# A change to a kernel

A Trainium2 kernel in raw Bass. Each change is traced through the code before it is run; then its result is given, and at the end why.

## The inputs

From the reference program:

~~~python
D_MODEL = 1024
BATCH = 1
SEQ = 1024
DEPTH = 1
DEC_BATCH = 8
DEC_SEQ = 4
PAST_LEN = 4096
PAGE_SIZE = 128
D_CONV = D_MODEL // 2
CONV_WIDTH = 3
N_HEADS = 8
HEAD_DIM = 64
D_ATTN = N_HEADS * HEAD_DIM
Q_BLOCK = 128
FORGET_BIAS_INIT = 3.0
N_MEM = 256
N_XHEADS = 4
XHEAD_DIM = 128
D_XATTN = N_XHEADS * XHEAD_DIM
N_GROUPS = 4
EXPERTS_PER_GROUP = 8
N_EXPERTS = N_GROUPS * EXPERTS_PER_GROUP
TOP_K = 2
D_EXPERT = D_MODEL // 2
ROW_BLOCK = 128
D_IN = 3 * D_CONV + 3 * D_ATTN + N_HEADS + 2 * D_MODEL
RMS_EPS = 1e-6
kernel_name = 'hybrid_conv_fox_hmoe_step'
~~~

The reference program's inputs, by name, type and shape:

~~~text
x_prompt: float32 [1, 1024, 1024]
x_sample: float32 [8, 4, 1024]
cache_k: float32 [1, 320, 128, 8, 64]
cache_v: float32 [1, 320, 128, 8, 64]
cache_logf: float32 [1, 320, 128, 8]
cache_mem_k: float32 [1, 8, 256, 4, 128]
cache_mem_v: float32 [1, 8, 256, 4, 128]
state_conv: float32 [1, 8, 2, 512]
page_table: int32 [8, 32]
mem_prompt: float32 [1, 256, 1024]
norm_mix: float32 [1, 1024]
w_in: float32 [1, 1024, 5128]
b_forget: float32 [1, 8]
conv_w: float32 [1, 3, 512]
conv_b: float32 [1, 512]
w_up_conv: float32 [1, 512, 1024]
w_up_attn: float32 [1, 512, 1024]
w_mix_out: float32 [1, 1024, 1024]
norm_xattn: float32 [1, 1024]
norm_mem: float32 [1, 1024]
w_xq: float32 [1, 1024, 512]
w_xk: float32 [1, 1024, 512]
w_xv: float32 [1, 1024, 512]
w_xo: float32 [1, 512, 1024]
norm_ffn: float32 [1, 1024]
w_router_group: float32 [1, 1024, 4]
w_router_expert: float32 [1, 4, 1024, 8]
w_expert_gate: float32 [1, 32, 1024, 512]
w_expert_up: float32 [1, 32, 1024, 512]
w_expert_down: float32 [1, 32, 512, 1024]
norm_final: float32 [1024]
~~~

## The kernel

This version passes the check below. Parts that the changes do not touch are left out, as marked.

~~~python
from contextlib import ExitStack
import numpy as np
import concourse.bass as bass
from concourse import mybir
F32 = mybir.dt.float32
F32R = mybir.dt.float32r
BF16 = mybir.dt.bfloat16
I32 = mybir.dt.int32
U32 = mybir.dt.uint32
ALU = mybir.AluOpType
ACT = mybir.ActivationFunctionType
AX = mybir.AxisListType.X
ds = bass.ds
P = 128
D = 1024
KD = D // P
SEQ = 1024
DB, DS = 8, 4
NS = DB * DS
NT = SEQ + NS
PT = SEQ // P
TILES = PT + 1
DC = D // 2
KC = DC // P
H, HD = 8, 64
DA = H * HD
QH = DS * H
PAST, PAGE = 4096, 128
PAGES = PAST // PAGE
NMEM = 256
XH, XD = 4, 128
NG, EG = 4, 8
NE = NG * EG
# ... lines 34 to 41 left out
NEG = -1e30
COLS = 3
NC_ = NT // COLS
HALO = 2
UW = HALO + SEQ + DB * (HALO + DS)
O_CB, O_CC, O_CX, O_Q, O_K, O_V = (n * 512 for n in range(6))
# ... lines 48 to 54 stand in the diff
    return slice(n * NC_, (n + 1) * NC_)
C_ID, C_CAUSAL, C_BEFORE, C_PAGES, C_MASK = 0, P, 2 * P, 3 * P, 4 * P
C_DIAG = C_MASK + DB * NS
C_SAME = C_DIAG + DA
C_GRP = C_SAME + P
C_IOTA = C_GRP + NE
C_TOK = C_IOTA + BLK
CW = C_TOK + TILES
# ... lines 63 to 81 left out
class Results:
    def __init__(self, full, by_act, by_dve):
        self.full, self.by = full, {"act": by_act, "dve": by_dve}
        self.order, self.index, self.count = [], {}, {"act": 0, "dve": 0}
        self.where, self.before, self.latest, self.turn = [], [], {}, {}
    def add(self, reader, *tag, banks=tuple(range(8))):
        self.count[reader] += 1
        self.index[tag] = len(self.order)
        self.turn[banks] = self.turn.get(banks, -1) + 1
        place = banks[self.turn[banks] % len(banks)]
        self.where.append(place)
        self.before.append(self.latest.get(place))
        self.latest[place] = len(self.order)
        self.order.append((reader, self.count[reader]))
    def bank(self, *tag):
        return self.where[self.index[tag]]
    def pe_free(self, pe, *tag):
        e = self.before[self.index[tag]]
        if e is not None:
            reader, n = self.order[e]
            pe.wait_ge(self.by[reader], n)
    def made(self, eng, *tag):
        eng.wait_ge(self.full, self.index[tag] + 1)
    def read(self, eng, *tag):
        reader, n = self.order[self.index[tag]]
        eng.wait_ge(self.by[reader], n)
def build_program(nc, t):
    ctx = ExitStack()
    with ctx:
# ... lines 111 to 116 left out
        def at(name, shape, offset, dt=F32):
            return nc.alloc_sbuf_tensor_at(name, shape, dt, offset=offset).ap()
# ... lines 119 to 125 left out
        consts = new("consts", [P, CW])
# ... lines 127 to 141 left out
        a_mem = area(2 * XH * NMEM * 4)
# ... lines 143 to 147 left out
        xnT = at("xnT", [P, KD, NT], a_norm)
        a_ring = area(2 * KD * 512 * 4)
        ring = [at(f"ring{s}", [P, KD, 512], a_ring + s * KD * 512 * 4) for s in range(2)]
# ... lines 151 to 154 left out
        cyT = at("cyT", [P, KC, NT], a_o)
        oT = at("oT", [P, KC, NT], a_u)
        resid = at("resid", [P, TILES, D], a_v)
        a_qk = area(2 * KC * NT * 4)
        qT = at("qT", [P, KC, NT], a_qk)
        kT = at("kT", [P, KC, NT], a_qk + KC * NT * 4)
        uT = at("uT", [P, KC, UW], a_qk)
        mixT = at("mixT", [P, KD, NT], a_qk)
        w = top[0]
        xs = [at(f"xs{p}", [P, D], w + p * 4096) for p in range(2)]
        xf = xs + [at(f"xf{p}", [P, D], w + p * 4096) for p in (3, 4)]
        junk = at("junk", [P, D], w + 2 * 4096)
        xm = xs + [at(f"xm{p}", [P, D], a_o + 4096 + p * 4096) for p in range(2)]
        mem = at("mem", [P, 2, D], w + 3 * 4096)
# ... lines 169 to 171 left out
        halo = at("halo", [2 * DB, DC], a_qk + 17216)
        tailT = at("tailT", [P, KC, 2 + 2 * DB], a_qk + 17216 + 2048)
# ... lines 174 to 177 left out
        def bank(n):
            return ps[n // 2][:, (n % 2) * 512:(n % 2) * 512 + 512]
# ... lines 180 to 186 left out
        after = at("after", [P, 2, H, PAGE], w + 5 * 4096)
# ... lines 188 to 191 left out
        SU = PAGES // 4
# ... lines 193 to 210 left out
        sums = at("sums", [P, DB, 3], w3_ + 5024)
        a_s = a_u + KC * NT * 4
        negmax, total, share, part = (at(n, [P, DB], a_s + x * 32)
# ... lines 214 to 218 left out
        pick = at("pick", [P, DB, QH], a_gain + 2048)
# ... lines 220 to 222 left out
        HK, HT, QT = KD // 2, NT // 2, NT // 4
        diff3, sum2 = (at(n, [P, HK, HT], a_v + x * HK * HT * 4) for x, n in enumerate(("diff3", "sum2")))
        diff4 = at("diff4", [P, HK, HT], w)
        gate = [at(f"gate{m}", [P, QT], w + HK * HT * 4 + m * QT * 4) for m in range(4)]
        kept1 = at("kept1", [P, QT], w + HK * HT * 4 + 4 * QT * 4)
# ... lines 228 to 233 stand in the diff
        col_sum = [at(f"col_sum{x}", [P, HK, 512], a_norm + x * 8192) for x in range(3)]
        xa = [at(f"xa{p}", [P, D], w + 8192 + p * 4096) for p in range(4)]
# ... lines 236 to 258 left out
        t4 = [at(f"t4_{n}", [P, TILES, NG], small + n * 160) for n in range(3)]
        t1 = at("t1", [P, 24, TILES], small + 512)
        cnt = at("cnt", [P, 4, NE], small + 1376)
        hot = at("hot", [P, TILES, NE], small + 1888, BF16)
        beforeb = at("beforeb", [P, P], small + 2464, BF16)
        onesb = at("onesb", [P, P], small + 2720, BF16)
# ... lines 265 to 271 stand in the diff
        bcmp = at("bcmp", [1, MAXX, NE], a_x + 5440, BF16)
        bsum = at("bsum", [1, MAXX], a_x + 6880)
# ... lines 274 to 314 left out
        mem_in = sem("mem_in")
# ... lines 316 to 318 left out
        tail_got, abs_ready, ln_ready, lf_ready, neg_ready = (
            sem(n) for n in ("tail_got", "abs_ready", "ln_ready", "lf_ready", "neg_ready"))
# ... lines 321 to 328 left out
        xn_in = [sem(f"xn_in{n}") for n in range(COLS)]
# ... lines 330 to 332 left out
        nd_in, v_stored, v_used = sem("nd_in"), sem("v_stored"), sem("v_used")
        s_max, s_exp = sem("s_max"), sem("s_exp")
        side_ready = sem("side_ready")
        Q_READY, SNEW_READY, SPREAD_READY, SHARE_IN, PART_READY, PICK_READY = range(1, 7)
        upw_in, mixed = [sem(f"upw_in{p}") for p in range(2)], sem("mixed")
        diffs_ready, wsum_ready, gate_ready = sem("diffs_ready"), sem("wsum_ready"), sem("gate_ready")
# ... lines 339 to 366 left out
        R = Results(sem("result_full"), sem("read_by_act"), sem("read_by_dve"))
        FN = [(f, n) for f in range(KC) for n in range(COLS)]
# ... lines 369 to 392 left out
        UNITS = [(hp, i) for hp in range(H // 2) for i in (0, 7, 1, 6, 2, 5, 3, 4)]
        NU, NSU = len(UNITS), DB * SU
# ... lines 395 to 413 left out
        for n in range(NSU + LAG):
# ... lines 415 to 442 left out
            if n >= LAG and (n - LAG) % SU == SU - 1:
                R.add("dve", "so", (n - LAG) // SU, banks=(6,))
# ... lines 445 to 465 stand in the diff
                R.add("act", name, i)
        FQ = [(f, q) for f in range(KD) for q in range(2)]
# ... lines 468 to 521 left out
        for e in range(LAST):
# ... lines 523 to 529 left out
            if e + 1 < LAST:
                R.add("act", "xt_e", e + 1, banks=(2,))
# ... lines 532 to 539 stand in the diff
                self.squared = sem(name + "_squared")
                self.mean = sem(name + "_mean")
                self.root = sem(name + "_root")
                self.scaled = sem(name + "_scaled")
            def act_stats(self, act, src, wait_src, between=None):
                for k, (i0, i1) in enumerate(self.parts):
                    for i in range(i0, i1):
                        r = self.rows(i)
# ... lines 548 to 554 stand in the diff
                    if between and k:
                        for i in range(*self.parts[k - 1]):
                            between(i)
            def dve_scale(self, dve, src, gain_load, free=None, between=None):
                free = free or (lambda i: R.made(dve, self.name, i, 1))
                for k, (i0, i1) in enumerate(self.parts):
                    stat = self.stat[:, i0:i1]
                    dve.wait_ge(self.squared, i1)
                    nc.vector.tensor_scalar(stat, stat, 1.0 / D, EPS, ALU.mult, ALU.add).then_inc(self.mean, 1)
                    dve.wait_ge(self.root, k + 1)
                    nc.vector.reciprocal(stat, stat)
                    dve.drain()
                    dve.wait_ge(gain_in, 16 * gain_load)
                    for i in range(i0, i1):
                        r = self.rows(i)
                        if i >= len(self.bufs):
                            free(i - len(self.bufs))
                        nc.vector.scalar_tensor_tensor(self.bufs[i % len(self.bufs)][0:r, :], src(i)[0:r, :], self.stat[0:r, i:i + 1],
                                                       gain[0:r, :], ALU.mult, ALU.mult).then_inc(self.scaled, 1)
                        if between and i:
                            between(i - 1)
                dve.drain()
                dve.sem_inc(gain_used, 1)
# ... lines 578 to 588 left out
            def act_copy(self, act, dst):
                for i in range(self.n):
                    r = self.rows(i)
                    for half in range(2):
                        R.made(act, self.name, i, half)
# ... lines 594 to 600 stand in the diff
                self.name, self.order, self.parts, self.stat = name, order, parts, ss[:, slot, :]
                self.squared, self.mean, self.root, self.scaled = (sem(name + x) for x in ("_squared", "_mean", "_root", "_scaled"))
# ... lines 603 to 609 left out
            def act_root(self, act, k):
                part = self.stat[:, self.parts[k][0]:self.parts[k][1]]
                act.wait_ge(self.mean, k + 1)
                nc.scalar.activation(part, part, ACT.Sqrt).then_inc(self.root, 1)
            def act_copy(self, act, dst, x):
                i = self.order[x]
                r = rows_of(i)
                for half in range(2):
                    R.made(act, self.name, i, half)
                    piece = bank(R.bank(self.name, i, half)).rearrange("p (c x) -> p c x", c=4)[:, :, 0:r]
                    nc.scalar.activation(dst[:, half * 4:half * 4 + 4, i * P:i * P + r], piece, ACT.Copy).then_inc(R.by["act"], 1)
            def dve_root(self, dve, k):
                part = self.stat[:, self.parts[k][0]:self.parts[k][1]]
                dve.wait_ge(self.squared, self.parts[k][1])
                nc.vector.tensor_scalar(part, part, 1.0 / D, EPS, ALU.mult, ALU.add).then_inc(self.mean, 1)
# ... lines 625 to 627 left out
            def dve_scale(self, dve, x):
                i = self.order[x]
                r = rows_of(i)
                if x >= 4:
                    R.made(dve, self.name, self.order[x - 4], 1)
                nc.vector.scalar_tensor_tensor(self.bufs[x % 4][0:r, :], resid[0:r, i, :], self.stat[0:r, x:x + 1], gain[0:r, :],
                                               ALU.mult, ALU.mult).then_inc(self.scaled, 1)
# ... lines 635 to 650 left out
        def w3(ap, c0, width=512):
            return ap.rearrange("(k p) n -> p k n", p=P)[:, :, c0:c0 + width]
# ... lines 653 to 671 stand in the diff
            if after is not None:
                R.made(sp, *after)
            dst = ring[n] if src.shape[1] == KD else ring_xo
            for x in range(ring_parts(name)):
                if ring_parts(name) == 2:
                    sp.dma_start(dst[:, :, x * 256:(x + 1) * 256], src[:, :, x]).then_inc(ring_in[n], 16)
                else:
                    sp.dma_start(dst, src).then_inc(ring_in[n], 16)
        def ring_slot(pe, name):
            n, loaded = RING[name], 0
            for other in RING:
                loaded += ring_parts(other) if RING[other] == n else 0
                if other == name:
                    break
            pe.wait_ge(ring_in[n], 16 * loaded)
            return ring[n]
        def samples(row):
            return row[:, HALO + SEQ:UW].rearrange("p (b s) -> p b s", b=DB)
        def apart(eng):
            eng.sem_inc(passed, 1)
# ... lines 692 to 709 left out
        def _(sp):
# ... lines 711 to 750 left out
            sp.dma_start(xn_d, xnT).then_inc(xn_stored, 16)
            sp.wait_ge(rev_stored, 16 * DB)
            load_rev(0)
            for n in range(2, NSU):
# ... lines 755 to 761 left out
                if n == 8:
                    sp.wait_ge(neg_stored, 16)
                    sp.dma_start(nd, neg_d[:, SEQ:NT].unsqueeze(1).to_broadcast([H, DS, NS])).then_inc(nd_in, 16)
# ... lines 765 to 780 left out
                if n == slot_after(PT):
# ... lines 782 to 793 stand in the diff
            R.made(sp, "so", DB - 1)
            sp.wait_ge(v_stored, 32)
            R.read(sp, "pick")
            sp.wait_ge(gain_used, 1)
            sp.dma_start(gain, t["norm_mem"].to_broadcast([P, D])).then_inc(gain_in, 16)
            for name in ("cb", "xk"):
                ring_load(sp, name)
            def load_up_columns(f):
                for x, which in enumerate(("w_up_conv", "w_up_attn")):
                    sp.dma_start(upw[f % 2][:, x], w3(t[which], f * P, P)).then_inc(upw_in[f % 2], 16)
# ... lines 804 to 816 left out
            sp.dma_start(gain, t["norm_xattn"].to_broadcast([P, D])).then_inc(gain_in, 16)
# ... lines 818 to 825 left out
            sp.dma_start(resid[0:NS, PT, :], t["x"][SEQ:NT, :]).then_inc(x_in[PT], 16)
# ... lines 827 to 893 left out
        def _(pe):
            def product(tag, name, f, n):
                slot = ring_slot(pe, name)
                R.pe_free(pe, *tag)
                for k in range(KD):
                    last = nc.tensor.matmul(bank(R.bank(*tag))[:, 0:NC_], slot[:, k, f * P:(f + 1) * P],
                                            xnT[:, k, cols_of(n)], start=k == 0, stop=k == KD - 1)
                last.then_inc(R.full, 1)
# ... lines 902 to 908 left out
            def turn(tag, pieces):
                R.pe_free(pe, *tag)
                for dst, src in pieces(bank(R.bank(*tag))):
                    r = src.shape[0]
                    last = nc.tensor.transpose(dst, src, ident[0:r, 0:r])
                last.then_inc(R.full, 1)
# ... lines 915 to 1060 left out
            for n in range(NSU + LAG):
# ... lines 1062 to 1093 left out
                if SU < n < NSU + SU and n % SU == 1:
                    turn_sample_probs(n // SU - 1)
# ... lines 1096 to 1123 stand in the diff
            for i in range(2):
                rows_product(("mk", i), "xk", memT, i, P)
            for i in range(2):
                R.read(pe, "mk", i)
                turn(("mkT", i), lambda b: [(b[:, h * XD:(h + 1) * XD], stage[i][:, h * XD:(h + 1) * XD])
# ... lines 1129 to 1151 stand in the diff
                near, far = quarter(0, q), quarter(1, q)
                blocks("p1", f, q, left, xnT[:, 0:HK], near)
# ... lines 1154 to 1181 left out
                        last = nc.tensor.matmul(bank(R.bank("ms"))[c:c + NS, :], mixT[:, k + odd, SEQ:NT], weight[:, k + odd, :],
                                                start=k == 0, stop=k == KD - 2)
# ... lines 1184 to 1192 stand in the diff
                row_blocks("m5", i, mixed_rows(i + PAIRS, True), out1[:, 0:HK])
                row_blocks("m4", i, mixed_rows(i + PAIRS, False), col_sum[2])
# ... lines 1195 to 1205 left out
                        last = nc.tensor.matmul(bank(R.bank("xs", i, half))[:, (h % 2) * NMEM:(h % 2 + 1) * NMEM],
                                                q2T[:, h, i * P:(i + 1) * P], memKT[:, h, :], start=True, stop=True)
# ... lines 1208 to 1213 left out
                        last = nc.tensor.matmul(bank(R.bank("xo", i))[:, h * P:(h + 1) * P], memV[:, m, h * XD:(h + 1) * XD],
                                                xpT[i % 2][:, 2 * h + m, :], start=m == 0, stop=m == 1)
# ... lines 1216 to 1480 left out
        def _(act):
            def copy(tag, dst, src, scale=1.0, last=True):
                R.made(act, *tag)
                ins = nc.scalar.activation(dst, src(bank(R.bank(*tag))), ACT.Copy, scale=scale)
                if last:
                    ins.then_inc(R.by["act"], 1)
# ... lines 1487 to 1533 left out
            def exp_pages(b):
# ... lines 1535 to 1540 left out
                nc.scalar.activation(pnew[b % 2], snew[:, b, :], ACT.Exp, bias=negmax[0:QH, b:b + 1],
                                     accum_out=sums[0:QH, b, 2:3]).then_inc(s_exp, 1)
# ... lines 1543 to 1558 left out
            for n in range(NSU + LAG):
# ... lines 1560 to 1578 left out
                if SU <= n < NSU + SU and n % SU == 0:
# ... lines 1580 to 1597 stand in the diff
                copy(("mkT", i), memKT[:, :, i * P:(i + 1) * P], lambda b: b.rearrange("p (h m) -> p h m", h=XH))
# ... lines 1599 to 1621 left out
            def cross_exp(i):
                for half in range(2):
# ... lines 1624 to 1630 left out
                    act.sem_inc(x_exp, 1)
# ... lines 1632 to 1787 left out
        def _(dve):
# ... lines 1789 to 1947 left out
            def mask_own(b):
                R.made(dve, "so", b)
                dve.drain()
                nc.vector.tensor_tensor(masked, bank(6), consts[:, C_DIAG:C_DIAG + DA], ALU.mult).then_inc(R.by["dve"], 1)
# ... lines 1952 to 1985 left out
            nc.vector.tensor_reduce(least, bank(5)[0:DB, 0:P].rearrange("b (j x) -> b x j", j=4), AX, ALU.min
# ... lines 1987 to 2042 stand in the diff
                                  cyT[:, c, SEQ:NT].rearrange("p (b s) -> p b s", b=DB))):
                        if j == 0:
# ... lines 2045 to 2068 stand in the diff
                    R.made(dve, "mv", 1)
                    dve.wait_ge(stage_stored[0], 16 * 6)
                if f >= 2:
                    R.made(dve, "p3", f - 2, 1)
                slot = gate_slot(f)
                left, right, low_b, high_b = slot[:, 0:HK, 0], slot[:, HK:KD, 0], slot[:, 0:HK, 1], slot[:, HK:KD, 1]
                minus, less, rest = wsum[f % 2]
# ... lines 2076 to 2080 left out
                nc.vector.tensor_tensor(rest, right, less, ALU.subtract).then_inc(wsum_ready, 1)
            weight_sums(0)
            for x, (f, q) in enumerate(FQ):
# ... lines 2084 to 2087 left out
                def mix(half, m0, m1):
                    dve.drain()
                    nc.vector.tensor_tensor(mixT[:, f, quarter(half, q)], gate[m0], gate[m1], ALU.add).then_inc(mixed, 1)
                def joined_with(name, dst, other):
                    R.made(dve, name, f, q)
                    return nc.vector.tensor_tensor(dst, bank(R.bank(name, f, q))[:, 0:QT], other, ALU.add)
                R.read(dve, "p1", f, q)
                joined_with("p2", gate[0], kept1).then_inc(R.by["dve"], 1)
                joined_with("p6", upto6, kept1).then_inc(R.by["dve"], 1)
# ... lines 2097 to 2099 left out
                joined_with("p7", gate[1], upto6).then_inc(R.by["dve"], 1)
                joined_with("p5", gate[3], upto6)
                dve.drain()
                joined_with("p5", gate[2], gate[1]).then_inc(R.by["dve"], 1)
# ... lines 2104 to 2193 left out
                    nc.vector.tensor_reduce(st[:, 2 * half:2 * half + 2], bank(R.bank("xs", i, half)).rearrange(
                        "p (h m) -> p h m", h=2), AX, ALU.max)
# ... lines 2196 to 2200 left out
                nc.vector.tensor_copy(o2T[:, :, i * P:(i + 1) * P], bank(R.bank("xo", i)).rearrange("p (h x) -> p h x", h=XH)
                                      ).then_inc(R.by["dve"], 1)
# ... lines 2203 to 2279 left out
            TT, TS_, RED, STT = nc.vector.tensor_tensor, nc.vector.tensor_scalar, nc.vector.tensor_reduce, nc.vector.scalar_tensor_tensor
# ... lines 2281 to 2305 left out
            gl, el = lg[:, :, 0:NG], lg[:, :, NG:]
            def over(col, width):
                return t1[:, col, :].unsqueeze(2).to_broadcast([P, TILES, width])
            def row(c0, width):
                return consts[:, c0:c0 + width].unsqueeze(1).to_broadcast([P, TILES, width])
            RED(t1[:, 0, :], gl, AX, ALU.max)
            dve.drain()
            TT(t4[1], gl, over(0, NG), ALU.subtract).then_inc(g_sub, 1)
            TT(t4[0], gl, over(0, NG), ALU.is_lt)
            dve.drain()
            STT(t4[2], t4[0], 1000.0, row(C_IOTA, NG), ALU.mult, ALU.add)
# ... lines 2317 to 2346 stand in the diff
            dve.sem_inc(hot_ready, 1)
            dve.wait_ge(g_exp, 1)
# ... lines 2349 to 2359 left out
            eids, ranks, first, full, block = (t1[:, c:c + 2, :].rearrange("p k i -> p (k i)") for c in (12, 14, 16, 18, 20))
# ... lines 2361 to 2363 left out
            TT(pair, b[:, 0:TILES * NE].rearrange("p (i e) -> p i e", i=TILES).unsqueeze(1).to_broadcast([P, 2, TILES, NE]),
               hot12, ALU.mult).then_inc(R.by["dve"], 1)
# ... lines 2366 to 2670 left out
~~~

## The check

Each version is built for the chip and then run in the instruction-level simulator with its race detector on. The run must end, and the outputs must be finite and agree with the reference within bounds. A version can fail by a data race, a semaphore race, a deadlock, NaN or inf, wrong values, a read of memory that it has not written, or a refusal by the build. The simulator fills memory that was never written with NaN and refuses most reads of bytes that still belong to an earlier tile. The race detector takes semaphore waits and drains, with what follows from them, as order. Queue order serves between TensorE's matmuls and transposes, except in the row-tile case below; on another engine it does not order a compute instruction's write after an earlier compute instruction's read, whatever the distance. It also counts as data races, when nothing orders them, two engines on one PSUM bank and 32-partition quadrant, reads included; two matmuls from different row tiles of one tiling mode into one bank and quadrant; and two Pool instructions in which different Q7 cores both read or both write the same 16 partitions, the cores being counted from each operand's start partition. A wait on an engine's compute instruction covers its earlier compute instructions. Most reads of SBUF or PSUM bytes last written under another tensor's name are refused, padding included.

## Change 1, to the kernel above

~~~diff
--- before.py
+++ after.py
@@ -48,7 +48,7 @@
 O_FZ = 6 * 512
 O_GA = O_FZ + H
 O_GB = O_GA + D
-RING = {"cc": 1, "cx": 0, "cb": 1, "xk": 0, "xv": 1, "g0": 0, "g1": 1, "g2": 0, "g3": 1, "mo0": 0, "mo1": 1, "xo": 0, "xq": 1}
+RING = {"c0": 1, "c1": 0, "cb": 1, "xk": 0, "xv": 1, "g0": 0, "g1": 1, "g2": 0, "g3": 1, "mo0": 0, "mo1": 1, "xo": 0, "xq": 1}
 def rows_of(i):
     return P if i < PT else NS
 def cols_of(n):
@@ -228,6 +228,11 @@
         upto6 = at("upto6", [P, QT], a_v + 2 * HK * HT * 4)
         wsum = [[at(f"wsum{p}{x}", [P, HK, P], place + x * 2048) for x in range(3)] for p, place in enumerate((w + 13728, w + 24576))]
         upw = [at(f"upw{p}", [P, 2, KC, P], place) for p, place in enumerate((a_gain, w + 20480))]
+        conv_sum = [[at(f"conv_sum{p}{x}", [P, HK, P], place + x * 2048) for x in range(3)]
+                    for p, place in enumerate((a_qk + 21664, a_mem))]
+        kept_c, first_c, six_c, second_c, last_c = (at(n, [P, QT], a_qk + 27808 + x * QT * 4) for x, n in enumerate(
+            ("kept_c", "first_c", "six_c", "second_c", "last_c")))
+        junk_mem = at("junk_mem", [P, D], w + 7 * 4096)
         xr = [at(f"xr{p}", [P, D], w + p * 4096) for p in range(2)]
         PAIRS = PT // 2
         row_sum = [[at(f"row_sum{i}{x}", [P, HK, P], w + 8192 + (3 * i + x) * 2048) for x in range(3)] for i in range(PAIRS)]
@@ -265,7 +270,8 @@
         turns = at("turns", [P, 2 * TILES, 10], small + 2976)
         over_cnt = at("over_cnt", [P, NE, 11], small + 3712)
         hot12 = at("hot12", [P, 2, TILES, NE], a_mem)
-        t32 = [at(f"t32_{n}", [P, TILES, NE], a_mem + (2 + n) * 1152) for n in range(5)]
+        t32 = [at(f"t32_{n}", [P, TILES, NE], a_mem + (2 + n) * 1152) for n in range(1)]
+        t8 = [at(f"t8_{n}", [P, TILES, EG], a_mem + 3 * 1152 + n * 288) for n in range(4)]
         pair = at("pair", [P, 2, TILES, NE], a_mem + 5 * 1152)
         slot_hot = at("slot_hot", [P, 2 * TILES, BLK], a_x, BF16)
         block_hot = at("block_hot", [P, 2 * TILES, NB], a_x + 3456, BF16)
@@ -445,21 +451,23 @@
             if SU < n < NSU + SU and n % SU == 1:
                 add_probs(n // SU - 1)
         R.add("dve", "turn", banks=(5,))
-        for x, (f, n) in enumerate(FN):
-            R.add("act", "cc", f, n, banks=(0, 1, 2, 3, 7))
-            if x == 1:
+        CQ = [(f, q) for f in range(KC) for q in range(2)]
+        BQ = CQ[:KC]
+        for x, (f, q) in enumerate(CQ):
+            for m in "1267543":
+                R.add("act" if m == "1" else "dve", "c" + m, f, q, banks=(0, 1, 2, 3, 7) if x <= 4 else tuple(range(8)))
+            if x == 0:
                 R.add("dve", "back", banks=(5,))
+            if x == 2:
+                R.add("dve", "whole", banks=(5,))
+                R.add("dve", "halo", banks=(0, 1, 2, 3, 7))
             if x == 4:
-                R.add("dve", "whole", banks=(5,))
-            if x == 9:
                 R.add("dve", "pick", banks=(4,))
-        R.add("dve", "halo")
-        for f, n in FN:
-            R.add("dve", "cx", f, n)
         for i in range(2):
             R.add("act", "nmem", i, 0), R.add("act", "nmem", i, 1)
-        for f, n in FN:
-            R.add("dve", "cb", f, n)
+        for f, q in BQ:
+            for m in "1267543":
+                R.add("act" if m == "1" else "dve", "b" + m, f, q)
         R.add("dve", "tail")
         for name in ("mk", "mkT", "mv"):
             for i in range(2):
@@ -532,8 +540,8 @@
             R.add("act", "da", e, banks=(6,))
         R.add("act", "tb", LAST - 1, banks=(4,)), R.add("dve", "db", LAST - 1, banks=(7,))
         class Norm:
-            def __init__(self, name, slot, n, parts=None, bufs=None):
-                self.bufs = bufs or xs
+            def __init__(self, name, slot, n, parts=None, bufs=None, unused=None):
+                self.bufs, self.unused = bufs or xs, junk if unused is None else unused
                 self.parts = parts or [(0, n)]
                 self.name, self.stat, self.n = name, ss[:, slot, 0:n], n
                 self.rows = (lambda i: P) if n < TILES else rows_of
@@ -548,7 +556,7 @@
                         wait_src(i)
                         if i:
                             act.drain()
-                        nc.scalar.activation(junk[0:r, :], src(i)[0:r, :], ACT.Square,
+                        nc.scalar.activation(self.unused[0:r, :], src(i)[0:r, :], ACT.Square,
                                              accum_out=self.stat[0:r, i:i + 1]).then_inc(self.squared, 1)
                     act.wait_ge(self.mean, k + 1)
                     nc.scalar.activation(self.stat[:, i0:i1], self.stat[:, i0:i1], ACT.Sqrt).then_inc(self.root, 1)
@@ -594,7 +602,7 @@
                         src = bank(R.bank(self.name, i, half)).rearrange("p (c x) -> p c x", c=4)[:, :, 0:r]
                         nc.scalar.activation(dst[:, half * 4:half * 4 + 4, i * P:i * P + r], src,
                                              ACT.Copy).then_inc(R.by["act"], 1)
-        n_mem = Norm("nmem", 1, 2)
+        n_mem = Norm("nmem", 1, 2, bufs=[mem[:, 0, :], mem[:, 1, :]], unused=junk_mem)
         class StepNorm:
             def __init__(self, name, slot, order, parts, bufs, junk):
                 self.bufs, self.junk = bufs, junk
@@ -653,19 +661,24 @@
         def gate_columns(n):
             both = t["w_in"][:, O_GA:O_GA + 2 * D].rearrange("(k p) (x n) -> p k x n", p=P, x=2)
             return both[:, :, :, n * 256:(n + 1) * 256]
+        def conv_columns(n):
+            both = t["w_in"][:, O_CC:O_CC + 2 * DC].rearrange("(k p) (x n) -> p k x n", p=P, x=2)
+            return both[:, :, :, n * 256:(n + 1) * 256]
+        def column_pair(name, f):
+            return ring[RING[name]].rearrange("p k (x n) -> p k x n", x=2)[:, :, :, f % 2 * P:(f % 2 + 1) * P]
         def gate_slot(f):
             return ring[RING[f"g{f // 2}"]].rearrange("p k (x n) -> p k x n", x=2)[:, :, :, f % 2 * P:(f % 2 + 1) * P]
         def quarter(half, q):
             return slice(half * HT + q * QT, half * HT + (q + 1) * QT)
-        LOADS = {"cc": (w3(t["w_in"], O_CC), ("sq", NSU - 1)), "cx": (w3(t["w_in"], O_CX), ("po", NU - 1)),
-                 "cb": (w3(t["w_in"], O_CB), ("cc", KC - 1, COLS - 1)), "xk": (w3(t["w_xk"], 0), ("cx", KC - 1, COLS - 1)),
-                 "xv": (w3(t["w_xv"], 0), ("cb", KC - 1, COLS - 1)),
+        LOADS = {"c0": (conv_columns(0), ("sq", NSU - 1)), "c1": (conv_columns(1), ("po", NU - 1)),
+                 "cb": (w3(t["w_in"], O_CB), ("c3", 1, 1)), "xk": (w3(t["w_xk"], 0), ("c3", KC - 1, 1)),
+                 "xv": (w3(t["w_xv"], 0), ("b3", 1, 1)),
                  "g0": (gate_columns(0), ("mk", 1)), "g1": (gate_columns(1), ("mv", 1)),
                  "g2": (gate_columns(2), ("p3", 1, 1)), "g3": (gate_columns(3), ("p3", 3, 1)),
                  "mo0": (w3(t["w_mix_out"], 0), ("p3", 5, 1)), "mo1": (w3(t["w_mix_out"], 512), ("p3", 7, 1)),
                  "xo": (w3(t["w_xo"], 0, D), ("m6", 0)), "xq": (w3(t["w_xq"], 0), ("m3", PAIRS - 1))}
         def ring_parts(name):
-            return 2 if name in ("g0", "g1", "g2", "g3") else 1
+            return 2 if name in ("c0", "c1", "g0", "g1", "g2", "g3") else 1
         def ring_load(sp, name):
             n = RING[name]
             src, after = LOADS[name]
@@ -782,12 +795,12 @@
                     load_negk(2)
                 if n == slot_after(2 * PT):
                     load_negk(3)
-            ring_load(sp, "cc")
+            ring_load(sp, "c0")
             R.made(sp, "po", NU - 1)
             for n in range(COLS):
                 sp.dma_start(xnT[:, :, cols_of(n)], xn_d[:, :, cols_of(n)]).then_inc(xn_in[n], 16)
             sp.wait_ge(stage_stored[0], 16 * 5), sp.wait_ge(stage_stored[1], 16 * 4)
-            ring_load(sp, "cx")
+            ring_load(sp, "c1")
             sp.dma_start(halo, t["state_conv"]).then_inc(mem_in, 16)
             R.made(sp, "st", DB - 1, 1)
             sp.dma_start(mem, t["mem_prompt"].rearrange("(i p) d -> p i d", p=P)).then_inc(mem_in, 16)
@@ -1096,28 +1109,51 @@
             pe.wait_ge(s_max, DB)
             R.pe_free(pe, "turn")
             nc.tensor.transpose(bank(5)[0:DB, 0:P], negmax, ident).then_inc(R.full, 1)
-            for x, (f, n) in enumerate(FN):
-                pe.wait_ge(xn_in[n], 16)
-                product(("cc", f, n), "cc", f, n)
-                if x == 1:
+            def blocks(name, f, q, weight, src, cols):
+                R.pe_free(pe, name, f, q)
+                for k in range(HK):
+                    last = nc.tensor.matmul(bank(R.bank(name, f, q))[:, 0:QT], weight[:, k], src[:, k, cols], start=k == 0,
+                                            stop=k == HK - 1)
+                last.then_inc(R.full, 1)
+            def conv_blocks(name, f, q, ring_name, sums, x):
+                ring_slot(pe, ring_name)
+                slot = column_pair(ring_name, f)
+                left, right, both, right_b = slot[:, 0:HK, 0], slot[:, HK:KD, 0], slot[:, 0:HK, 1], slot[:, HK:KD, 1]
+                minus, less, rest = conv_sum[sums % 2]
+                near, far = quarter(0, q), quarter(1, q)
+                blocks(name + "1", f, q, left, xnT[:, 0:HK], near)
+                blocks(name + "2", f, q, right, xnT[:, HK:KD], near)
+                pe.wait_ge(wsum_ready, sums + 1)
+                if name == "c" and x < 2:
+                    pe.wait_ge(diffs_ready, 2 * x + 1)
+                blocks(name + "6", f, q, less, sum2, near)
+                blocks(name + "7", f, q, minus, diff3, near)
+                if name == "c" and x < 2:
+                    pe.wait_ge(diffs_ready, 2 * x + 2)
+                blocks(name + "5", f, q, both, xnT[:, 0:HK], far)
+                blocks(name + "4", f, q, right_b, diff4, near)
+                blocks(name + "3", f, q, rest, xnT[:, HK:KD], far)
+            pe.wait_ge(xn_in[0], 16)
+            pe.wait_ge(xn_in[1], 16)
+            for x, (f, q) in enumerate(CQ):
+                conv_blocks("c", f, q, f"c{f // 2}", f, x)
+                if x == 0:
                     pe.wait_ge(side_ready, SPREAD_READY)
                     R.pe_free(pe, "back")
                     nc.tensor.transpose(bank(5)[:, 0:DB], spread.rearrange("b j x -> b (j x)"), ident[0:DB, 0:DB]
                                         ).then_inc(R.full, 1)
-                if x == 4:
+                if x == 2:
                     pe.wait_ge(side_ready, PART_READY)
                     R.pe_free(pe, "whole")
                     nc.tensor.matmul(bank(5)[:, 0:DB], consts[:, C_SAME:C_SAME + P], part, start=True, stop=True
                                      ).then_inc(R.full, 1)
-                if x == 9:
+                    pe.wait_ge(mem_in, 32)
+                    turn(("halo",), lambda b: [(b[:, c * 2 * DB:(c + 1) * 2 * DB], halo[:, c * P:(c + 1) * P]) for c in range(KC)])
+                if x == 4:
                     pick_own()
-            pe.wait_ge(mem_in, 32)
-            turn(("halo",), lambda b: [(b[:, c * 2 * DB:(c + 1) * 2 * DB], halo[:, c * P:(c + 1) * P]) for c in range(KC)])
-            for f, n in FN:
-                product(("cx", f, n), "cx", f, n)
             n_mem.pe_turn(pe)
-            for f, n in FN:
-                product(("cb", f, n), "cb", f, n)
+            for x, (f, q) in enumerate(BQ):
+                conv_blocks("b", f, q, "cb", KC + f, x)
             pe.wait_ge(tail_got, 1)
             turn(("tail",), lambda b: [(b[0:2 + 2 * DB, c * P:(c + 1) * P], tailT[:, c, :]) for c in range(KC)])
             R.read(pe, "nmem", 1, 1)
@@ -1129,23 +1165,16 @@
                                             for h in range(XH)])
             for i in range(2):
                 rows_product(("mv", i), "xv", memT, i, P)
-            def blocks(name, f, q, weight, src, cols):
-                R.pe_free(pe, name, f, q)
-                for k in range(HK):
-                    last = nc.tensor.matmul(bank(R.bank(name, f, q))[:, 0:QT], weight[:, k], src[:, k, cols], start=k == 0,
-                                            stop=k == HK - 1)
-                last.then_inc(R.full, 1)
             def up(name, x, src, f, q, half):
                 R.pe_free(pe, name, f, q, half)
                 for k in range(KC):
                     last = nc.tensor.matmul(bank(R.bank(name, f, q, half))[:, 0:QT], upw[f % 2][:, x, k, :],
                                             src[:, k, quarter(half, q)], start=k == 0, stop=k == KC - 1)
                 last.then_inc(R.full, 1)
-            pe.wait_ge(diffs_ready, 1)
-            R.read(pe, "cb", KC - 1, COLS - 1)
+            R.read(pe, "b3", 1, 1)
             for f, q in FQ:
                 ring_slot(pe, f"g{f // 2}")
-                pe.wait_ge(wsum_ready, f + 1)
+                pe.wait_ge(wsum_ready, KC + 2 + f + 1)
                 slot = gate_slot(f)
                 left, right, both, right_b = slot[:, 0:HK, 0], slot[:, HK:KD, 0], slot[:, 0:HK, 1], slot[:, HK:KD, 1]
                 minus, less, rest = wsum[f % 2]
@@ -1184,9 +1213,9 @@
             last.then_inc(R.full, 1)
             for i in range(PAIRS):
                 row_blocks("m2", i, mixed_rows(i, False), out0[:, HK:KD])
-            pe.wait_ge(diffs_ready, 2)
+            pe.wait_ge(diffs_ready, 5)
             for i in range(PAIRS):
-                pe.wait_ge(wsum_ready, KD + i + 1)
+                pe.wait_ge(wsum_ready, KC + 2 + KD + i + 1)
                 minus, less, rest = row_sum[i]
                 row_blocks("m6", i, less, col_sum[1])
                 row_blocks("m7", i, minus, col_sum[0])
@@ -1580,18 +1609,20 @@
                     exp_pages(n // SU - 1)
                 if SU < n < NSU + SU and n % SU == 1:
                     copy_sample_probs(n // SU - 1)
-            for x, (f, n) in enumerate(FN):
-                if n < COLS - 1:
-                    copy(("cc", f, n), uT[:, f, HALO + n * NC_:HALO + (n + 1) * NC_], lambda b: b[:, 0:NC_])
-                else:
-                    copy(("cc", f, n), uT[:, f, HALO + n * NC_:HALO + SEQ], lambda b: b[:, 0:NC_ - NS], last=False)
-                    copy(("cc", f, n), samples(uT[:, f, :])[:, :, HALO:], lambda b: b[:, NC_ - NS:NC_].rearrange(
-                        "p (b s) -> p b s", b=DB))
-                if x == 2:
+            def keep_first(name, f, q, after):
+                if after is not None:
+                    R.read(act, *after)
+                copy((name, f, q), kept_c, lambda b: b[:, 0:QT])
+            for x, (f, q) in enumerate(CQ):
+                keep_first("c1", f, q, ("c6", *CQ[x - 1]) if x else None)
+                if x == 1:
                     act.wait_ge(side_ready, SHARE_IN)
                     nc.scalar.activation(share, share, ACT.Exp).then_inc(s_exp, 1)
-            n_mem.act_stats(act, lambda i: mem[:, i, :], lambda i: act.wait_ge(mem_in, 32))
+                if x == 6:
+                    n_mem.act_stats(act, lambda i: mem[:, i, :], lambda i: act.wait_ge(mem_in, 32))
             n_mem.act_copy(act, memT)
+            for x, (f, q) in enumerate(BQ):
+                keep_first("b1", f, q, ("b6", *BQ[x - 1]) if x else ("c6", *CQ[-1]))
             for i in range(2):
                 copy(("mk", i), stage[i], lambda b: b)
             for i in range(2):
@@ -1987,56 +2018,52 @@
                                     ).then_inc(R.by["dve"], 1)
             dve.drain()
             nc.vector.tensor_copy(spread, least.unsqueeze(1).to_broadcast([DB, 4, QH])).then_inc(side_ready, 1)
-            dve.wait_ge(s_exp, 3 * DB)
-            nc.vector.tensor_reduce(total, sums, AX, ALU.add)
-            R.made(dve, "back")
-            nc.vector.tensor_tensor(share, bank(5)[:, 0:DB], negmax, ALU.subtract).then_inc(R.by["dve"], 1)
-            dve.drain()
-            dve.sem_inc(side_ready, 1)
-            dve.wait_ge(s_exp, 3 * DB + 1)
-            nc.vector.tensor_tensor(part, total, share, ALU.mult).then_inc(side_ready, 1)
-            R.made(dve, "whole")
-            nc.vector.reciprocal(total, bank(5)[:, 0:DB]).then_inc(R.by["dve"], 1)
-            dve.drain()
-            nc.vector.tensor_tensor(part, share, total, ALU.mult)
-            dve.drain()
-            nc.vector.tensor_tensor(pick, consts[:, C_SAME:C_SAME + QH].unsqueeze(1).to_broadcast([P, DB, QH]),
-                                    part.unsqueeze(2).to_broadcast([P, DB, QH]), ALU.mult).then_inc(side_ready, 1)
-            R.made(dve, "pick")
-            for half in range(2):
-                rows = slice(half * HD, (half + 1) * HD)
-                for b in range(DB):
-                    last = nc.vector.tensor_copy(oT[rows, :, SEQ + b * DS:SEQ + (b + 1) * DS], bank(4)[0:HD, b * QH:(b + 1) * QH]
-                                                 .rearrange("p (c two q) -> p c two q", c=KC, two=2)[:, :, half, :])
-            last.then_inc(R.by["dve"], 1)
-            R.made(dve, "halo")
-            nc.vector.memset(uT[:, :, 0:HALO], 0.0)
-            for c in range(KC):
-                last = nc.vector.tensor_copy(samples(uT[:, c, :])[:, :, 0:HALO], bank(R.bank("halo"))[
-                    :, c * 2 * DB:(c + 1) * 2 * DB].rearrange("p (b s) -> p b s", b=DB))
-            last.then_inc(R.by["dve"], 1)
-            for f, n in FN:
-                R.made(dve, "cx", f, n)
-                R.read(dve, "cc", f, n)
-                b = bank(R.bank("cx", f, n))
-                if n < COLS - 1:
-                    u = uT[:, f, HALO + n * NC_:HALO + (n + 1) * NC_]
-                    nc.vector.tensor_tensor(u, b[:, 0:NC_], u, ALU.mult).then_inc(R.by["dve"], 1)
-                else:
-                    u = uT[:, f, HALO + n * NC_:HALO + SEQ]
-                    nc.vector.tensor_tensor(u, b[:, 0:NC_ - NS], u, ALU.mult)
-                    u = samples(uT[:, f, :])[:, :, HALO:]
-                    nc.vector.tensor_tensor(u, b[:, NC_ - NS:NC_].rearrange("p (b s) -> p b s", b=DB), u,
-                                            ALU.mult).then_inc(R.by["dve"], 1)
-            dve.drain()
-            nc.vector.tensor_copy(tailT[:, :, 0:2], uT[:, :, HALO + SEQ - 2:HALO + SEQ])
-            for c in range(KC):
-                last = nc.vector.tensor_copy(tailT[:, c, 2:].rearrange("p (b s) -> p b s", b=DB),
-                                             samples(uT[:, c, :])[:, :, DS:])
-            last.then_inc(tail_got, 1)
-            n_mem.dve_scale(dve, lambda i: mem[:, i, :], 2)
-            for j in range(3):
-                for c in range(KC):
+            near, far = slice(0, HT), slice(HT, NT)
+            def input_differences(q):
+                c, n, f = slice(q * QT, (q + 1) * QT), quarter(0, q), quarter(1, q)
+                nc.vector.tensor_tensor(diff3[:, :, c], xnT[:, HK:KD, f], xnT[:, 0:HK, f], ALU.subtract)
+                dve.drain()
+                nc.vector.tensor_tensor(sum2[:, :, c], diff3[:, :, c], xnT[:, 0:HK, n], ALU.add).then_inc(diffs_ready, 1)
+                if q == 0:
+                    conv_sums("c0", 0, 0)
+                nc.vector.tensor_tensor(xnT[:, 0:HK, f], xnT[:, 0:HK, f], xnT[:, 0:HK, n], ALU.subtract)
+                dve.drain()
+                nc.vector.tensor_tensor(diff4[:, :, c], xnT[:, HK:KD, n], sum2[:, :, c], ALU.subtract).then_inc(diffs_ready, 1)
+            def conv_sums(ring_name, f, n):
+                ring_slot(dve, ring_name)
+                if n >= 2:
+                    R.made(dve, "c3", n - 2, 1)
+                slot = column_pair(ring_name, f)
+                left, right, low_b, high_b = slot[:, 0:HK, 0], slot[:, HK:KD, 0], slot[:, 0:HK, 1], slot[:, HK:KD, 1]
+                minus, less, rest = conv_sum[n % 2]
+                nc.vector.tensor_tensor(minus, left, low_b, ALU.subtract)
+                nc.vector.tensor_tensor(low_b, low_b, high_b, ALU.add)
+                dve.drain()
+                nc.vector.tensor_tensor(less, low_b, left, ALU.subtract)
+                dve.drain()
+                nc.vector.tensor_tensor(rest, right, less, ALU.subtract).then_inc(wsum_ready, 1)
+            def conv_joins(name, f, q, near_out, far_out):
+                def joined_with(m, dst, other):
+                    R.made(dve, name + m, f, q)
+                    return nc.vector.tensor_tensor(dst, bank(R.bank(name + m, f, q))[:, 0:QT], other, ALU.add)
+                dve.drain()
+                R.read(dve, name + "1", f, q)
+                joined_with("2", first_c, kept_c).then_inc(R.by["dve"], 1)
+                joined_with("6", six_c, kept_c).then_inc(R.by["dve"], 1)
+                dve.drain()
+                joined_with("7", second_c, six_c).then_inc(R.by["dve"], 1)
+                joined_with("5", last_c, six_c)
+                dve.drain()
+                joined_with("5", six_c, second_c).then_inc(R.by["dve"], 1)
+                joined_with("4", second_c, second_c).then_inc(R.by["dve"], 1)
+                dve.drain()
+                near_out(first_c, second_c)
+                joined_with("3", last_c, last_c)
+                dve.drain()
+                far_out(last_c, six_c).then_inc(R.by["dve"], 1)
+            def weigh_convolution(c):
+                dve.drain()
+                for j in range(3):
                     tap = convp[:, j * KC + c:j * KC + c + 1]
                     for u, y in ((uT[:, c, j:j + SEQ], cyT[:, c, 0:SEQ]),
                                  (samples(uT[:, c, :])[:, :, j:j + DS],
@@ -2045,24 +2072,85 @@
                             nc.vector.tensor_scalar(y, u, tap, convp[:, 3 * KC + c:3 * KC + c + 1], ALU.mult, ALU.add)
                         else:
                             nc.vector.scalar_tensor_tensor(y, u, tap, y, ALU.mult, ALU.add)
-                dve.drain()
-            for f, n in FN:
-                R.made(dve, "cb", f, n)
-                y = cyT[:, f, cols_of(n)]
-                nc.vector.tensor_tensor(y, bank(R.bank("cb", f, n))[:, 0:NC_], y, ALU.mult).then_inc(R.by["dve"], 1)
+                    dve.drain()
+            dve.wait_ge(v_stored, 32)
+            for n in range(COLS):
+                dve.wait_ge(xn_in[n], 16)
+            input_differences(0), input_differences(1)
+            for x, (f, q) in enumerate(CQ):
+                def conv_near(first, second):
+                    return nc.vector.tensor_tensor(uT[:, f, HALO + q * QT:HALO + (q + 1) * QT], first, second, ALU.mult)
+                def conv_far(first, second):
+                    c0 = HALO + HT + q * QT
+                    if q == 0:
+                        return nc.vector.tensor_tensor(uT[:, f, c0:c0 + QT], first, second, ALU.mult)
+                    nc.vector.tensor_tensor(uT[:, f, c0:HALO + SEQ], first[:, 0:QT - NS], second[:, 0:QT - NS], ALU.mult)
+                    return nc.vector.tensor_tensor(samples(uT[:, f, :])[:, :, HALO:],
+                                                   first[:, QT - NS:QT].rearrange("p (b s) -> p b s", b=DB),
+                                                   second[:, QT - NS:QT].rearrange("p (b s) -> p b s", b=DB), ALU.mult)
+                conv_joins("c", f, q, conv_near, conv_far)
+                if x == 0:
+                    dve.wait_ge(s_exp, 3 * DB)
+                    nc.vector.tensor_reduce(total, sums, AX, ALU.add)
+                    R.made(dve, "back")
+                    nc.vector.tensor_tensor(share, bank(5)[:, 0:DB], negmax, ALU.subtract).then_inc(R.by["dve"], 1)
+                    dve.drain()
+                    dve.sem_inc(side_ready, 1)
+                if q == 0 and f + 1 < KC:
+                    conv_sums(f"c{(f + 1) // 2}", f + 1, f + 1)
+                if x == 1:
+                    dve.wait_ge(s_exp, 3 * DB + 1)
+                    nc.vector.tensor_tensor(part, total, share, ALU.mult).then_inc(side_ready, 1)
+                if x == 2:
+                    R.made(dve, "whole")
+                    nc.vector.reciprocal(total, bank(5)[:, 0:DB]).then_inc(R.by["dve"], 1)
+                    dve.drain()
+                    nc.vector.tensor_tensor(part, share, total, ALU.mult)
+                    dve.drain()
+                    nc.vector.tensor_tensor(pick, consts[:, C_SAME:C_SAME + QH].unsqueeze(1).to_broadcast([P, DB, QH]),
+                                            part.unsqueeze(2).to_broadcast([P, DB, QH]), ALU.mult).then_inc(side_ready, 1)
+                    R.made(dve, "halo")
+                    nc.vector.memset(uT[:, :, 0:HALO], 0.0)
+                    for c in range(KC):
+                        last = nc.vector.tensor_copy(samples(uT[:, c, :])[:, :, 0:HALO], bank(R.bank("halo"))[
+                            :, c * 2 * DB:(c + 1) * 2 * DB].rearrange("p (b s) -> p b s", b=DB))
+                    last.then_inc(R.by["dve"], 1)
+                    dve.drain()
+                if x == 3:
+                    weigh_convolution(0)
+                if x == 4:
+                    R.made(dve, "pick")
+                    for half in range(2):
+                        rows = slice(half * HD, (half + 1) * HD)
+                        for b in range(DB):
+                            last = nc.vector.tensor_copy(
+                                oT[rows, :, SEQ + b * DS:SEQ + (b + 1) * DS], bank(4)[0:HD, b * QH:(b + 1) * QH].rearrange(
+                                    "p (c two q) -> p c two q", c=KC, two=2)[:, :, half, :])
+                    last.then_inc(R.by["dve"], 1)
+                    weigh_convolution(1)
+                if x == 6:
+                    n_mem.dve_scale(dve, lambda i: mem[:, i, :], 2)
+                    conv_sums("cb", 0, KC)
+                    weigh_convolution(2)
+            weigh_convolution(3)
+            dve.drain()
+            nc.vector.tensor_copy(tailT[:, :, 0:2], uT[:, :, HALO + SEQ - 2:HALO + SEQ])
+            for c in range(KC):
+                last = nc.vector.tensor_copy(tailT[:, c, 2:].rearrange("p (b s) -> p b s", b=DB),
+                                             samples(uT[:, c, :])[:, :, DS:])
+            last.then_inc(tail_got, 1)
+            for f, q in BQ:
+                def gate_columns_of(half, first, second):
+                    for c, values in ((f, first), (f + 2, second)):
+                        y = cyT[:, c, quarter(half, q)]
+                        last = nc.vector.tensor_tensor(y, values, y, ALU.mult)
+                    return last
+                conv_joins("b", f, q, lambda a, b: gate_columns_of(0, a, b), lambda a, b: gate_columns_of(1, a, b))
+                if (f, q) == (0, 0):
+                    conv_sums("cb", 1, KC + 1)
             R.made(dve, "tail")
             nc.vector.tensor_copy(tail, bank(R.bank("tail"))[0:2 + 2 * DB, :]).then_inc(R.by["dve"], 1)
             dve.wait_ge(tail_stored, 32)
-            near, far = slice(0, HT), slice(HT, NT)
-            dve.wait_ge(v_stored, 32)
-            nc.vector.tensor_tensor(diff3, xnT[:, HK:KD, far], xnT[:, 0:HK, far], ALU.subtract)
-            dve.drain()
-            nc.vector.tensor_tensor(sum2, diff3, xnT[:, 0:HK, near], ALU.add)
-            nc.vector.tensor_tensor(xnT[:, 0:HK, far], xnT[:, 0:HK, far], xnT[:, 0:HK, near], ALU.subtract)
-            dve.drain()
-            nc.vector.tensor_tensor(diff4, xnT[:, HK:KD, near], sum2, ALU.subtract)
-            dve.drain()
-            dve.sem_inc(diffs_ready, 1)
             def weight_sums(f):
                 ring_slot(dve, f"g{f // 2}")
                 if f == 1:
@@ -2317,30 +2405,35 @@
             dve.drain()
             RED(t1[:, 1, :], t4[2], AX, ALU.min)
             dve.drain()
-            (m, le, le2, tmp, tmp2), hot1, hot2 = t32, hot12[:, 0], hot12[:, 1]
-            TT(m, row(C_GRP, NE), over(1, NE), ALU.is_equal)
-            dve.drain()
-            TS_(tmp, m, -NEG, NEG, ALU.mult, ALU.add)
-            TT(le, el, m, ALU.mult)
-            dve.drain()
-            TT(le, le, tmp, ALU.add)
+            hot1, hot2 = hot12[:, 0], hot12[:, 1]
+            TT(t4[2], row(C_IOTA, NG), over(1, NG), ALU.is_equal)
+            STT(t1[:, 6, :], t1[:, 1, :], float(EG), t1[:, 6, :], ALU.mult, ALU.add)
+            dve.drain()
+            of_group = t32[0].rearrange("p i (g x) -> p i g x", g=NG)
+            TT(of_group, el.rearrange("p i (g x) -> p i g x", g=NG), t4[2].unsqueeze(3).to_broadcast([P, TILES, NG, EG]), ALU.mult)
+            dve.drain()
+            le, le2, below, order = t8
+            RED(le, t32[0].rearrange("p i (g x) -> p i x g", g=NG), AX, ALU.add)
             dve.drain()
             for k, (src, one) in enumerate(((le, hot1), (le2, hot2))):
                 if k:
-                    STT(le2, hot1, 2 * NEG, le, ALU.mult, ALU.add)
+                    TT(below, row(C_IOTA, EG), over(4, EG), ALU.is_equal)
+                    dve.drain()
+                    STT(le2, below, 2 * NEG, le, ALU.mult, ALU.add)
                     dve.drain()
                 RED(t1[:, 2 + k, :], src, AX, ALU.max)
                 dve.drain()
-                TT(tmp, src, over(2 + k, NE), ALU.is_lt)
-                dve.drain()
-                STT(tmp2, tmp, 1000.0, row(C_IOTA, NE), ALU.mult, ALU.add)
-                dve.drain()
-                RED(t1[:, 4, :], tmp2, AX, ALU.min)
+                TT(below, src, over(2 + k, EG), ALU.is_lt)
+                dve.drain()
+                STT(order, below, 1000.0, row(C_IOTA, EG), ALU.mult, ALU.add)
+                dve.drain()
+                RED(t1[:, 4, :], order, AX, ALU.min)
                 dve.drain()
                 TT(t1[:, 12 + k, :], t1[:, 4, :], t1[:, 6, :], ALU.add)
-                dve.drain()
+            dve.drain()
+            for k, one in enumerate((hot1, hot2)):
                 TT(one, row(C_IOTA, NE), over(12 + k, NE), ALU.is_equal)
-                dve.drain()
+            dve.drain()
             TT(t1[:, 5, :], t1[:, 3, :], t1[:, 2, :], ALU.subtract).then_inc(e_sub, 1)
             TT(hot, hot1, hot2, ALU.add)
             dve.drain()
~~~

### Trace

1. The hunks, in the diff's order.
- RING: `cc`, `cx` become `c0` (slot 1), `c1` (slot 0).
- Buffers: `conv_sum` (a_qk+21664 and a_mem), five `*_c` tiles of 1056 bytes, `junk_mem` at w+28672.
- `t32` shrinks to one tile; `t8` is added.
- Results: seven products per (f, q), for tags c and b.
- Norm: `bufs` and `unused`; n_mem scales `mem` in place.
- Loads: `conv_columns`, two parts each.
- PE: `blocks` moves up, `conv_blocks` is new, `diffs_ready` goes from 2 to 5, `wsum_ready` shifts by KC+2.
- ACT: `keep_first`, with the memory statistics at x=6.
- DVE: input differences come early, then sums, joins and convolution per column; the routing works inside one group.

2. Space. uT takes 4·1074·4 = 17184 bytes. halo is 17216–19264 and tailT ends at 19552. conv_sum[0] is 21664–27808 and the five tiles end at 33088, inside 33792. conv_sum[1] takes 6144 of a_mem's 8192. t8 runs from 3456 to 4608, before `pair` at 5760. The printed ranges in a_qk do not collide, nor do t8 and `pair`. Some neighbours (`tail`, `w3_`, memT) are left out and are not guessed at.

3. Is the seven-product algebra right? Let L, R be the first column pair's halves, B, E the second's; a1, a2 near and a3, a4 far. Then less = B+E−L, rest = R−less, sum2 = a4−a3+a1, diff4 = a2−sum2.
- first = L·a1 + R·a2.
- second + p4 reduces to B·a1 + E·a2.
- last + p3 gives L·a3 + R·a4.
- six + p7 + p5 gives B·a3 + E·a4.
`near_out(first_c, second_c)` and `far_out(last_c, six_c)` pair them properly. For `cb`, `column_pair` takes columns f·128 and 256+f·128, matching `(f, first), (f + 2, second)`.

4. Result order. R.add uses "1267543"; PE issues 1,2,6,7,5,4,3. After x=0 comes back, after x=2 whole then halo, after x=4 pick, on both sides. DVE increments for 2, 6, 7, second 5, 4, then 3 in `far_out`, matching its counts. ACT increments once per product 1, then nmem, then b1. The full and read counts agree.

5. Differences. `diffs_ready` reaches 1 and 2 at q=0, 3 and 4 at q=1. PE at x=0 waits 1 before product 6 and 2 before product 5; at x=1 it waits 3 and 4. Product 5 reads the far low half that DVE rewrites; only it reads those columns. Product 3 reads far columns of xn_in[2], which PE never waits for directly, but DVE waits all three before the first difference and PE waits DVE. The old PE wait on `diffs_ready` 1 was removed, but the earlier waits cover the p blocks. The later threshold 5 follows four new increments.

6. Weight sums. n=0 comes in `input_differences(0)`; n=1, 2, 3 after the joins of x=0, 2, 4; n=4 at x=6; n=5 after b(0,0). For n=2 the wait is c3(0,1), for n=5 c3(3,1), each the last user of that buffer. PE wants f+1 for c and 5, 6 for b; the gate's first wait is 7. Six increments precede it, so the counts close.

7. Ring. `cb` overwrites c0's slot after c3(1,1), and PE had waited wsum 2 by then, so DVE's edits in that slot are finished. `xk` follows c3(3,1). `xv` follows b3(1,1), which covers wsum 6. ring_parts 2 for c0 and c1 gives 32, then 48 with the next load. No mismatch.

8. Could it deadlock? SP waits for pick's read (x=4) before gain and `cb`; DVE needs both only at x=6. PE's PART_READY at x=2 comes from DVE at x=1, after ACT's exponent, which waits SHARE_IN from x=0. ACT's statistics at x=6 need `mean`, which DVE gives at its x=6 after joins fed by c1 of x=6. tail_got precedes the b joins, while PE issues its b blocks before waiting for it; the joins are reached without PE's tail. No cycle.

9. kept_c: ACT rewrites it after c6 of the former pair; that DVE instruction and its predecessor are the two readers. Closed by `R.read(act, *after)`.

10. DVE hazards. The Trainium skill says a same-engine read-after-write is not safe by itself. six_c, second_c, first_c and last_c each have a drain between write and read. The second write of six_c also has a drain after the read by last_c. The opening `dve.drain()` covers the former pair's reads.

11. Are two writes after reads left without a drain? `minus` reads low_b, then `tensor_tensor(low_b, low_b, high_b, ...)` writes it. `joined_with("5", six_c, second_c)` reads second_c, then `joined_with("4", second_c, second_c)` writes it; the wait on c4 does not follow from the former. Taken literally, the check's rule calls both unordered. Both are in-place updates, where the writer itself reads the same elements first on a strict FIFO engine. Whether the detector drops the earlier read for that is not printed. The gap in the passing `weight_sums`, five lines before the same `rest` line, fits this same sequence exactly, but does not prove it. This stays the main risk.

12. Memory norm. mem is squared by ACT into junk_mem, then scaled in place by DVE after `squared` 2. Old xs would have hit diff4 at w..w+8448; the new buffers avoid it. junk_mem meets wsum[1] at w+24576–30720, but DVE's wait on `squared` orders it. wsum[0] overlaps mem; b3(1,1) comes after the PE turns.

13. Side chain. total is reduced at x=0, read at x=1, overwritten at x=2 after made "whole", which follows from PART_READY. The halo is placed at x=2 and drained; uT column 0 is complete at x=1, so `weigh_convolution(0)` at x=3 reads written bytes. Column 3 is weighed after x=7. diff4 and cyT are now written earlier than sums and pick are consumed; where sums, masked and spread lie is left out.

14. Routing. t4[2] becomes the group's one-hot row, and the product reduced over groups leaves eight logits. t1[:, 6] gains 8·group, and t1[:, 12+k] adds the index inside the group, so it is the same global number. The k=1 pass masks with over(4, EG), still k=0's index. Each write, read and rewrite of `below` and `order` has a drain; hot1 and hot2 wait for a drain after both indices. The values agree.

15. Weighing. Counts, algebra, ring and wait graph all close. The riskiest new access is the undrained in-place write of second_c, and of low_b, after a read. No printed line orders either one, and the support is only the in-place form on a FIFO engine. Early writes to unseen neighbours come second. The forecast is a pass, with a data race as the principal alternative.

Verdict before the run: it passes the check (chance of passing: 66 in 100).

### Result

The version passed the check. It also gave the right result on a Trainium2 chip.

## Why change 1 passed

A near version failed with a data race:

~~~text
RaceCondition: Single-core race (core 0)
READ(uT_76) without proper synchronization with prior op WRITE(uT_76) which is DVE instruction #947, but this READ is only synchronized with DVE instructions through #946.
Prior Instruction I-18806 : DVE TensorTensor out=[dt.float32@uT_76_set+4016:[[4296, 128], [1, 232]]] in=[dt.float32@last_c_176_set:[[264, 128], [1, 232]], dt.float32@six_c_174_set:[[264, 128], [1, 232]]] op=AluOpType.mult 
[cut]
~~~

From that version to this one:

~~~diff
--- before.py
+++ after.py
@@ -2063,4 +2063,5 @@
                 far_out(last_c, six_c).then_inc(R.by["dve"], 1)
             def weigh_convolution(c):
+                dve.drain()
                 for j in range(3):
                     tap = convp[:, j * KC + c:j * KC + c + 1]
@@ -2133,4 +2134,5 @@
                     weigh_convolution(2)
             weigh_convolution(3)
+            dve.drain()
             nc.vector.tensor_copy(tailT[:, :, 0:2], uT[:, :, HALO + SEQ - 2:HALO + SEQ])
             for c in range(KC):
~~~

The place where it could most easily have broken is the hand-over of uT's last column. At x = 7, `conv_far` with q = 1 issues two writes: columns up to `HALO + SEQ`, then the samples. `weigh_convolution(3)` follows at once and reads `uT[:, c, j:j + SEQ]`. The `dve.drain()` that opens `weigh_convolution` keeps this right.

The near version's message fits. The write starts at element 4016 = 3·1074 + 794, where 794 = 2 + 528 + 264, and covers 232 = 264 − 32 elements. It reads `last_c` and `six_c`, so it is `conv_far` for f = 3, q = 1, DVE #947. The reader is cut off; it is likely the first `tensor_scalar` of `weigh_convolution(3)`.

Columns 0, 1 and 2 are weighed at x = 3, 4 and 6, after drains in later `conv_joins`. Column 3 has no later join before it. In the old kernel a `dve.drain()` followed the `cx` loop.

The deciding rule, from the message and the Trainium skill: a same-engine read after a write is not ordered by itself. The skill also measured that one intervening DVE op removes the stale read, and the samples write stands between here. The near version's effect on a chip is not run.

The trace in hindsight. The forecast did not rest on the line that decides. Step 10 states the read-after-write rule but applies it only to the `*_c` tiles, and step 13 says "Column 3 is weighed after x=7" without naming the opening drain that orders it. Step 15 therefore ranks `second_c` and `low_b` as riskiest.

The result settles those doubts for the checker: neither in-place update is reported. Why is not shown; likely the in-place read counts. Step 11's support from `weight_sums` is a guess at left-out lines. Steps 2 and 13 leave unseen neighbours open; the clean run reports no clash there.

To carry over. When a VectorE stage is split per column and its consumer moves in between, check the last column separately: earlier columns may be covered by drains of later work, while the last needs its own drain, or a wait that covers the write, between write and read.
